# A change to a kernel

A Trainium2 kernel in raw Bass. Each change is traced through the code before it is run; then its result is given, and at the end why.

## The inputs

From the reference program:

~~~python
D_MODEL = 1024
BATCH = 1
SEQ = 512
DEPTH = 2
GRID_W = 64
CTX_LEN = 256
N_EVEN = (DEPTH + 1) // 2
N_ODD = DEPTH // 2
NORM_EPS = 1e-6
N_MOD = 6
SSD_WIDTH = D_MODEL
SSD_HEAD_DIM = 64
SSD_HEADS = SSD_WIDTH // SSD_HEAD_DIM
SSD_STATE = 128
SSD_GROUPS = 2
SSD_CONV = 3
SSD_CHUNK = 128
SSD_XBC = SSD_WIDTH + 2 * SSD_GROUPS * SSD_STATE
DT_PROJ_SCALE = 0.1
HY_WIDTH = D_MODEL
HY_SHORT = 3
HY_BANDS = 16
HY_EMB = 1 + 2 * HY_BANDS
HY_FFN = 64
HY_FAST_DECAY = 0.3
HY_SLOW_DECAY = 1.5
HY_DECAY_TARGET = 1e-2
COL_XBC = SSD_WIDTH
COL_DT = COL_XBC + SSD_XBC
COL_HY = COL_DT + 2 * SSD_HEADS
IN_COLS = COL_HY + 3 * HY_WIDTH
MIX_WIDTH = SSD_WIDTH + HY_WIDTH
ATTN_HEAD_DIM = 64
ATTN_Q_HEADS = 16
ATTN_KV_HEADS = 4
ATTN_GROUP = ATTN_Q_HEADS // ATTN_KV_HEADS
ATTN_Q_WIDTH = ATTN_Q_HEADS * ATTN_HEAD_DIM
ATTN_KV_WIDTH = ATTN_KV_HEADS * ATTN_HEAD_DIM
QKV_COLS = ATTN_Q_WIDTH + 2 * ATTN_KV_WIDTH
ATTN_SCALE = ATTN_HEAD_DIM ** -0.5
WINDOW = 128
ATTN_BLOCK = 128
~~~

The reference program's inputs, by name, type and shape:

~~~text
x: float32 [1, 512, 1024]
c: float32 [1, 1024]
ctx: float32 [1, 256, 1024]
c_ctx: float32 [1024]
ada_w: float32 [2, 1024, 6144]
ada_b: float32 [2, 6144]
norm1_g: float32 [2, 1024]
norm2_g: float32 [2, 1024]
hy_in_w: float32 [1, 1024, 5664]
ssd_conv_w: float32 [1, 3, 1536]
ssd_conv_b: float32 [1, 1536]
ssd_dt_bias: float32 [1, 2, 16]
ssd_a_log: float32 [1, 2, 16]
ssd_d: float32 [1, 16]
ssd_norm_g: float32 [1, 1024]
hy_conv_w: float32 [1, 3, 3072]
hy_conv_b: float32 [1, 3072]
hy_w1: float32 [1, 33, 64]
hy_b1: float32 [1, 64]
hy_w2: float32 [1, 64, 64]
hy_b2: float32 [1, 64]
hy_w3: float32 [1, 64, 64]
hy_b3: float32 [1, 64]
hy_w4: float32 [1, 64, 2048]
hy_freq: float32 [1, 3, 64]
hy_bias: float32 [1, 1024]
hy_out_w: float32 [1, 2048, 1024]
attn_qkv_w: float32 [1, 1024, 1536]
attn_sinks: float32 [1, 16]
attn_out_w: float32 [1, 1024, 1024]
ffn_w_in: float32 [2, 1024, 5632]
ffn_w_out: float32 [2, 2816, 1024]
final_g: float32 [1024]
~~~

## The kernel

This version passes the check below. Parts that the changes do not touch are left out, as marked.

~~~python
import concourse.bass as bass
import numpy as np
from concourse import mybir
from contextlib import ExitStack
D = 1024
LAT, CTX = 512, 256
TOK = LAT + CTX
P = 128
KT = D // P
HEADS, HD, GROUPS, STATE = 16, 64, 2, 128
XBC_BLKS = (D + 2 * GROUPS * STATE) // P
HY_FFN, HY_BANDS = 64, 16
# ... lines 13 to 18 left out
EPS = 1e-6
# ... lines 20 to 28 left out
SEGS = ((0, LAT), (LAT, TOK))
# ... lines 30 to 36 left out
VEC_W = _at
IDENT, ONES, KGTJ, KLTJ, LE, GE, ROT, MLEFT, MRIGHT = range(9)
# ... lines 39 to 51 left out
    for layer in range(2):
# ... lines 53 to 59 left out
JOBS, AT = weight_jobs()
# ... lines 61 to 64 left out
    for kind, layer, _ in JOBS:
# ... lines 66 to 80 left out
G0 = AT["out0"]
# ... lines 82 to 93 left out
class Count:
    def __init__(self, eng, sem):
        self.eng, self.sem, self.n, self.i, self.per = eng, sem, 0, None, 0
# ... lines 97 to 102 left out
    def link(self, ins):
        self.eng.wait_ge(self.sem, self.inc(ins))
# ... lines 105 to 112 left out
def build_kernel(nc, A, out):
# ... lines 114 to 119 left out
    with ctx:
        def sb(name, shape):
            return ctx.enter_context(nc.sbuf_tensor(name, shape, f32))
        def sem(name):
            return ctx.enter_context(nc.semaphore(name))
        x_at = -(-nc.sbuf_base // 32) * 32
        Xt = sb("residual", [P, KT * TOK])
        X = Xt[:, :].rearrange("p (k t) -> p k t", k=KT)
        hn_at = -(-nc.sbuf_base // 32) * 32
        HNt = sb("normed", [P, KT * TOK])
        w_at = -(-nc.sbuf_base // 32) * 32
        W = sb("weights", [P, SLOTS, JT, P])
        C = sb("consts", [P, 9, P])
        V = sb("vectors", [P, VEC_W])
        MOD = sb("mods", [P, 2, 48, 2])
        GA = sb("gains", [P, 4, KT, 2])
        CS = sb("silu_c", [P, KT, 2])
        Tt = sb("temps", [P, 4 * TOK])
        r_at = -(-nc.sbuf_base // 32) * 32
        R = sb("phase", [P, 29184])
# ... lines 140 to 142 left out
        SPU = sb("softplus_tmp", [P, 2, 192])
# ... lines 144 to 147 left out
        WDH, WDL = part("w_dt_hi", spu_at, 0, KT, 32), part("w_dt_lo", wd_at, 0, KT, 32)
        HNH0 = part("normed_first_hi", x_at, 0, KT, TOK)
# ... lines 150 to 152 left out
        HNL = part("normed_lo", hn_at, 0, KT, TOK)
# ... lines 154 to 157 left out
        HN = HNt[:, :].rearrange("p (k t) -> p k t", k=KT)
        T = Tt[:, :].rearrange("p (k t) -> p k t", k=4)
        def region(at, *dims):
            n = 1
            for d in dims:
                n *= d
            names = "abcd"[:len(dims)]
            ap = R[:, at:at + n]
            if len(dims) == 1:
                return ap
            return ap.rearrange(f"p ({' '.join(names)}) -> p {' '.join(names)}",
                                **{names[i]: dims[i] for i in range(1, len(dims))})
        def inside(base, at, *dims):
            n = 1
            for d in dims:
                n *= d
            names = "abcd"[:len(dims)]
            ap = base[:, at:at + n]
            if len(dims) == 1:
                return ap
            return ap.rearrange(f"p ({' '.join(names)}) -> p {' '.join(names)}",
                                **{names[i]: dims[i] for i in range(1, len(dims))})
        KS = region(0, 2, 6, D)
        UT = region(12288, 6, KT, P)
# ... lines 182 to 184 left out
        SD = region(17408, 2, 6, 512)
        W4 = region(23552, 2 * D)
        HF = inside(Xt, 0, 3, TOK)
        WIN = inside(HNt, 0, 6, 512)
        INV = inside(HNt, 3072, 2, 512)
# ... lines 190 to 195 stand in the diff
        ZT = inside(Xt, 2560, TOK)
        Z = region(0, KT, TOK)
        XBC = region(18432, XBC_BLKS, TOK)
        XT_ = region(6144, 6, KT, P)
        BT = region(27648, 6, 2, P)
        QT = region(0, KT, LAT)
# ... lines 202 to 208 left out
        AST = region(14336, 256)
# ... lines 210 to 216 left out
        BST = [inside(HNt, 5120, 4, P), spare[:, 1024:1536].rearrange("p (a b) -> p a b", a=4)]
        CBM = inside(HNt, 5632, 2, 2, P)
        HST = inside(Tt, 0, 2, 1024)
        DTS = inside(Tt, 2048, 1024)
        DTP = DTS[:, 0:192].rearrange("p (t h) -> p t h", t=6)
# ... lines 222 to 234 stand in the diff
        def dvec(name, base, i, step=1):
            at = i * step + (_cols[name] + base)
            return V[:, bass.ds(at, 1)] if not isinstance(at, int) else V[:, at:at + 1]
        w_loaded = [[sem(f"w_loaded{s}{b}") for b in range(2)] for s in range(SLOTS)]
        w_hi, w_lo = sem("weights_hi_ready"), sem("weights_lo_ready")
        blocks_done = sem("blocks_done")
        pair_free = [sem(f"pair_free{u}") for u in range(3)]
        a_ch, v_ch, g_ch = sem("act_order"), sem("dve_order"), sem("pool_order")
        x_in, c_in, v_in, small_in, t3_in, t4_in, win_in, rope_in = (
            sem(n) for n in ("x_in", "c_in", "v_in", "small_in", "t3_in", "t4_in", "win_in", "rope_in"))
        silu_c, mods_a, mods_b = sem("silu_c_ready"), sem("mods_a_ready"), sem("mods_b_ready")
        gains_ready = sem("gains_ready")
        names = """filter_bias filter_mm filter_arg filter_reduced filter_sin
# ... lines 248 to 250 left out
            x_stored xt_mm xt_copied dt_mm dt_abs dt_exp dt_ready dec_mm dec_ready dx_ready states_zero
            step_at step_seg step_exp step_mc step_y step_cb step_cbm step_xdt step_xde step_st step_added
            step_state step_b yz_ready yn_ready
# ... lines 254 to 260 stand in the diff
         u_ready, tp_mm, tp_copied, u_mm, u_prod, p_ready, inv_mm, g_ready,
         xs_ready, xt_mm, xt_copied, dt_mm, dta_raw, sp_exp, dt_a, dec_mm, dec_ready, dx_ready, st_zero,
         s_at, s_seg, s_exp, s_mc, s_y, s_cb, s_cbm, s_xdt, s_xde, s_st, s_yadd,
         s_stf, s_bst, yz_ready, yn_ready,
# ... lines 265 to 271 stand in the diff
            eng.wait_ge(pair_free[PLAN[gs[0]][b][0]], along([PLAN[g][b][1] + 1 for g in gs], i))
        def loops(eng, n, body, chain=None, per=0):
# ... lines 274 to 304 left out
        def _(sp):
            def load(gs, i, old):
                s = gs[0] % SLOTS
                for b in range(2):
                    if old == "steps":
                        sp.wait_ge(s_y, 4 * STEPS)
                    if old in ("product", "steps"):
                        sp.wait_ge(blocks_done, along([2 * (g - SLOTS) + 1 + b for g in gs], i))
# ... lines 313 to 316 left out
            def run(first, end, old):
                full = (end - first) // SLOTS
                def turn(i):
                    for r in range(SLOTS):
                        load([first + n * SLOTS + r for n in range(full)], i, old)
                loops(sp, full, turn)
                for g in range(first + full * SLOTS, end):
                    load([g], 0, old)
# ... lines 325 to 335 left out
        def _(pe):
            mm = pe.matmul
# ... lines 338 to 347 left out
            def tiles(gs, acc, b, n, rhs, segs, first, last, by_tile=None):
# ... lines 349 to 374 left out
            def ada(gs, i):
                for part in range(2):
                    jobs = [g + part for g in gs]
                    s = jobs[0] % SLOTS
                    for b in range(2):
                        half_ready(jobs, i, b)
                        if part == b == 0 and not (len(gs) == 1 and PAIR[gs[0]] == 0):
                            pe.wait_ge(row_copied, along([PAIR[g] for g in gs], i))
# ... lines 383 to 386 left out
                        ins.then_inc(blocks_done, 1)
            def flips(gs, i):
                pe.wait_ge(row_copied, along([PAIR[g] + 1 for g in gs], i))
                row = ROWS[PAIR[gs[-1]] >= 8]
                for q in range(4):
                    col = along([4 * JOBS[g][2] + 2 * q + 96 * JOBS[g][1] for g in gs], i)
                    dst = PS[:, 7, bass.ds(col, 2)] if not isinstance(col, int) else PS[:, 7, col:col + 2]
                    ins = mm(dst, row[0:2, q * P:q * P + P], C[0:2, IDENT, 0:2], start=True, stop=True)
                ins.then_inc(flipped, 1)
            hn = lambda k: (HNH0[:, k, :], HNL[:, k, :])
            def norm_sums(segs=SEGS):
                for k in range(KT):
                    pe.wait_ge(sq_ready, k + 1)
                    for a, b in segs:
# ... lines 401 to 410 stand in the diff
            rows = []
            def fill():
                if rows:
                    flips([rows.pop()], 0)
                if early:
                    rows.append(early.pop(0))
                    ada([rows[0]], 0)
            pe.wait_ge(small_in, 16 * 6)
            for layer in range(3):
                if layer:
                    pe.wait_ge(mlp_sin, layer)
                for a, b in SEGS:
                    if layer == 0:
                        ins = mm(PSF[0:64, a:b], W1S[0:HY_EMB, :], ZT[0:HY_EMB, a:b], start=True, stop=True)
                    else:
# ... lines 426 to 431 stand in the diff
                for t in range(6):
                    n = 6 * c + t
# ... lines 434 to 437 left out
                    for j in range(2):
                        ins = mm(PS[:, 2 * (n % 2) + j, :], HF[0:64, 2, t * P:t * P + P],
                                 W4[0:64, D * j + 512 * c:D * j + 512 * c + 512], start=True, stop=True)
                    ins.then_inc(kg_mm, 1)
                    if t % 2:
# ... lines 443 to 452 stand in the diff
                    L = LAT if lat else CTX
# ... lines 454 to 491 left out
            for c in range(2):
                for f in range(6):
# ... lines 494 to 496 left out
                    if n < 2:
                        pe.wait_ge(pair_free[n % 2], uses(n % 2, AT["x0"]))
# ... lines 499 to 528 left out
            def z_turn(i):
                gs = [AT["z"] + 3 * n for n in range(4)]
                two_blocks(gs, i, hn, between=lambda: flips([g - 2 for g in gs], i))
# ... lines 532 to 537 stand in the diff
                    pe.wait_ge(xs_ready, blk + 1)
                    if blk:
                        pe.wait_ge(xt_copied, blk)
                    for t in range(6):
                        ins = pe.transpose(TP[:, t * P:t * P + P], XBC[:, blk, t * P:t * P + P], C[:, IDENT, :])
                    ins.then_inc(xt_mm, 1)
# ... lines 544 to 565 stand in the diff
            pe.wait_ge(xt_copied, 10)
            for u in range(2):
                pe.wait_ge(pair_free[u], uses(u, AT["out0"]))
# ... lines 569 to 578 left out
            def segs(s, d, b):
# ... lines 580 to 583 left out
                mm(PS[:, 2 * r + 1, :], C[:, ONES, :], AT2[:, r, :], start=True, stop=True).then_inc(s_seg, 1)
            def heads(s, d, b):
# ... lines 586 to 592 left out
                for h in range(4 * b, 4 * b + 4):
                    hh = h - 4 * b
                    acc = PSF[64 * (h % 2):64 * (h % 2) + 64, 3072 + P * (h // 2):3072 + P * (h // 2) + P]
# ... lines 596 to 666 left out
            for t in range(6):
                acc = PSF[:, 2048 + 256 * t:2048 + 256 * t + 256] if t < 4 else PS[:, 7, 256 * (t - 4):256 * (t - 3)]
# ... lines 669 to 683 left out
            def attend(i, first):
                pe.wait_ge(at_q, i + 1)
                def scores(n):
                    b, h = divmod(n, 4)
                    lo, hi = max(b - 1, 0) * P, min(b + 2, 4) * P
# ... lines 689 to 745 left out
            pe.wait_ge(at_otlo, 16)
# ... lines 747 to 751 left out
        def _(act):
# ... lines 753 to 757 left out
            act.dma_start(V[:, 0:VEC_W - 2], A["vec"]).then_inc(v_in, 16)
# ... lines 759 to 764 left out
            act.dma_start(C[:, :, :], A["const"].rearrange("p (a b) -> p a b", a=9)).then_inc(c_in, 16)
            act.dma_start(WIN[:, :, :], A["window"][:, 0, :, :]).then_inc(win_in, 16)
            act.dma_start(BB[:, :], A["hy_bias"][0:1, 0:512].broadcast_to([P, 512])).then_inc(bias_in, 16)
            act.dma_start(C3[:, :, :], A["tab3"].rearrange("p (a b) -> p a b", a=2)).then_inc(t3_in, 16)
            act.dma_start(WD[:, :, :], A["w_dt"]).then_inc(wdt_in, 16)
# ... lines 770 to 773 left out
            def copy_row(gs, i):
                act.wait_ge(blocks_done, along([2 * g + 4 for g in gs], i))
                first = len(gs) == 1 and PAIR[gs[0]] == 0
                if not first:
                    act.wait_ge(flipped, along([PAIR[g] for g in gs], i))
                run(ROWS[PAIR[gs[-1]] >= 8][0:2, :], PS[0:2, 6, :], ACT.Copy).then_inc(row_copied, 1)
            for layer in range(3):
                act.wait_ge(mlp_mm, layer + 1)
                act.wait_ge(fb_ready, 1)
                run(HF[0:64, layer, :], PSF[0:64, 0:TOK], Id, scale=FBV[0:64, layer:layer + 1],
# ... lines 784 to 790 stand in the diff
                    act.wait_ge(kg_sd, n + 1)
                    if n:
                        act.wait_ge(ssq_added, n)
                    run(SQ2[:, :, :], SD[:, :, t, :], ACT.Square).then_inc(kg_sq, 1)
# ... lines 795 to 820 stand in the diff
                if wait:
                    wait()
                u = PLAN[gs[0]][b][0]
                apart()
                run(T[:, tbuf, :], pair(u), Id, scale=blk(wname), bias=blk(bname)).then_inc(cv_act, 1)
# ... lines 826 to 838 left out
            def copy_u(i):
                act.wait_ge(tp_mm, i + 1)
                apart()
                dst = UT[:, :, bass.ds(i, 1) if not isinstance(i, int) else slice(i, i + 1), :]
                run(dst, TP.rearrange("p (t a c) -> p t a c", t=6, a=1), ACT.Copy).then_inc(tp_copied, 1)
# ... lines 844 to 863 left out
            def z_turn(i):
                gs = [AT["z"] + 3 * n for n in range(4)]
                copy_row([g - 2 for g in gs], i)
                for b in range(2):
                    act.wait_ge(blocks_done, along([2 * g + 1 + b for g in gs], i))
                    apart()
                    blk = i * 2 + b
                    dst = Z[:, blk, :] if isinstance(blk, int) else \
                        Z[:, bass.ds(blk, 1), :].rearrange("p a b -> p (a b)")
                    run(dst, pair(b), ACT.Silu).then_inc(pair_free[b], 1)
            loops(act, 4, z_turn)
            def copy_x(blk):
                act.wait_ge(xt_mm, blk + 1)
                if blk < 8:
                    dst = XT_[:, :, blk, :]
                else:
# ... lines 880 to 885 stand in the diff
                    blk = 2 * n + b
                    def free():
                        if blk < 2:
                            act.wait_ge(g_ready, 8)
                    if blk >= 2:
                        act.wait_ge(xs_ready, blk - 1)
                    conv_first([g], 0, b, "scw", "scb", lambda nm: dvec(nm, (12 if nm == "scw" else 0), blk), b, free)
                for b in range(2):
                    blk = 2 * n + b
# ... lines 895 to 912 stand in the diff
                    apart()
                run(BST[d][:, 0:2, :], XBC[:, 8:10, bass.ds(t * P, P)], ACT.Copy)
                run(BST[d][:, 2:4, :], BT[:, bass.ds(t, 1), :, :].rearrange("p a b c -> p (a b) c"),
                    ACT.Copy).then_inc(s_bst, 1)
            def turn(s0, chunks, last):
                for d in range(2):
                    s = s0 + d
                    for b in range(4):
                        if b == 3 and not (last and d == 1):
                            place_b(s + 1, 1 - d, chunks[d + 2])
                        act.wait_ge(s_seg, s * 4 + (b + 1))
                        if not (isinstance(s, int) and s == 0 and b < 2):
                            act.wait_ge(s_y, s * 4 + (b - 1))
                        r = b % 2
                        run(LEB[:, r, :], PSF[:, 1024 * r:1024 * r + 1024], ACT.Exp).then_inc(s_exp, 1)
            place_b(0, 0, 4)
            chunk_turns(act, turn)
            for k in range(KT):
                act.wait_ge(yz_ready, k + 1)
                if k >= 2:
                    act.wait_ge(sq_mm, k - 1)
                run(T[:, k % 2, :], XBC[:, k, :], ACT.Square).then_inc(sq_ready, 1)
# ... lines 935 to 941 stand in the diff
                act.wait_ge(n_mul, KT + k + 1)
# ... lines 943 to 949 stand in the diff
                    name = f"up{layer}{half}"
                    done = FH * (2 * layer + half)
                    def up(gs, i, r):
                        act.wait_ge(blocks_done, along([2 * g + 1 for g in gs], i))
                        act.wait_ge(pair_free[1], along([PLAN[g][1][1] for g in gs], i))
                        run(T[:, 0, lo:hi], pair(0)[:, lo:hi], ACT.Silu).then_inc(pair_free[0], 1)
                        read(gs, i, 1, act)
                        apart()
                        run(at_row(HIDH, r)[:, lo:hi], T[:, 1, lo:hi], ACT.Copy).then_inc(hid_hi, 1)
# ... lines 959 to 965 stand in the diff
                w = LAT if n < 4 else TOK
                for b in range(2):
                    m = 2 * n + b
                    act.wait_ge(blocks_done, 2 * g + 1 + b)
                    if m >= 2:
                        act.wait_ge(q_done, m - 1)
                    run(T[:, b, 0:w], pair(b)[:, 0:w], ACT.Copy).then_inc(pair_free[b], 1)
            g = AT["qkv"] + 5
            act.wait_ge(blocks_done, 2 * g + 2)
            run(VT[:, 0:4, :], PSF[:, 2048:3072].rearrange("p (t c) -> p t c", t=4), ACT.Copy).then_inc(v_done, 1)
            act.wait_ge(blocks_done, 2 * g + 2)
            run(VT[:, 4:6, :], PS[:, 7, :].rearrange("p (t c) -> p t c", t=2), ACT.Copy).then_inc(v_done, 1)
            def attend(i, first):
# ... lines 979 to 985 left out
                run(AST[:, 200:204], V[:, bass.ds(at, 4)], ACT.Copy).then_inc(at_group, 1)
# ... lines 987 to 989 left out
                run(QG[:, :, :], src, ACT.Copy).then_inc(at_q, 1)
                act.wait_ge(at_group, i + 1)
                def probs(n):
# ... lines 993 to 1001 left out
                    run(PR[:, r, 0:w], PSF[:, 1024 * r + c0:1024 * r + 768], ACT.Exp, scale=ATTN_SCALE,
                        bias=AST[:, 32 + n:33 + n], accum_out=AST[:, 96 + n:97 + n]).then_inc(at_exp, 1)
                def out_copy(b):
                    act.wait_ge(at_ot, i * 4 + (b + 1))
                    apart()
                    run(OTH[:, bass.ds(i * 2, 2), b * P:b * P + P],
                        PS[:, 7, 0:256].rearrange("p (a c) -> p a c", a=2), ACT.Copy).then_inc(at_othi, 1)
# ... lines 1009 to 1015 left out
            with act.Fori(1, KV) as i:
# ... lines 1017 to 1023 stand in the diff
            TS, TT, STT = dve.tensor_scalar, dve.tensor_tensor, dve.scalar_tensor_tensor
# ... lines 1025 to 1039 left out
            def mods(layer, lo, hi):
                ab = V[:, _cols["ada_b"] + 48 * layer + lo:_cols["ada_b"] + 48 * layer + hi]
                return TT(MOD[:, layer, lo:hi, :], MODP[:, layer, lo:hi, :],
                          ab.unsqueeze(2).broadcast_to([P, hi - lo, 2]), ALU.add)
# ... lines 1044 to 1052 stand in the diff
                    n = 6 * c + t
                    if t == 0:
# ... lines 1055 to 1057 left out
                    dve.wait_ge(kg_mm, n + 1)
# ... lines 1059 to 1062 left out
                    if t in (0, 4):
                        ch.link(dve.memset(hb[0:1, :], 0.0))
                    TT(SD[:, 0, t, :], hf, hb, ALU.add)
                    TT(SD[:, 1, t, :], hf, hb, ALU.subtract).then_inc(kg_sd, 1)
# ... lines 1067 to 1073 stand in the diff
                        n = 12 * c + 2 * f + j
                        dst = KS[:, j, f, 512 * c:512 * c + 512]
                        dve.wait_ge(kd_mm, n + 1)
                        ins = TT(dst, PS[:, n % 4, :], inv, ALU.mult)
                        if j == 0:
# ... lines 1079 to 1100 stand in the diff
                    for j, (a, b) in enumerate(segs):
                        ins = TS(HN[:, k, a:b], HN[:, k, a:b], GA[:, which, k, j:j + 1],
                                 MOD[:, layer, 8 * shift + k, j:j + 1], ALU.mult, ALU.add)
# ... lines 1104 to 1109 left out
            def next_high(gs, i, b):
                if gs[-1] + 1 < len(JOBS):
                    dve.wait_ge(blocks_done, along([2 * g + 1 + b for g in gs], i))
                    split_high([SPLIT[NTH[g] + 1] for g in gs], i, b)
            dve.wait_ge(wdt_in, 16)
            dve.tensor_copy(WDH[:, :, :], WD[:, :, :]).then_inc(wdt_hi, 1)
# ... lines 1116 to 1118 left out
            dve.wait_ge(flipped, 8)
# ... lines 1120 to 1125 left out
            def conv(gs, i, b, wname, n, blk, count):
                dve.wait_ge(cv_act, count)
                p, t = pair(PLAN[gs[0]][b][0]), T[:, b, :]
                w0, w2 = blk(wname, 0), blk(wname, 2 * n)
                for w, shift in ((w0, -1), (w2, 1)):
                    for j, (lo, hi) in enumerate(SEGS):
                        a, e = (lo + 1, hi) if shift < 0 else (lo, hi - 1)
                        ins = STT(t[:, a:e], p[:, a + shift:e + shift], w, t[:, a:e], ALU.mult, ALU.add)
                    if shift < 0:
                        ch.link(ins)
                ins.then_inc(pair_free[PLAN[gs[0]][b][0]], 1)
# ... lines 1137 to 1156 left out
            for n in range(4):
# ... lines 1158 to 1162 left out
                for b in range(2):
                    j = 2 * n + b
                    dve.wait_ge(inv_mm, j + 1)
                    STT(G[:, j, 0:LAT], TP[:, 0:LAT], 1.0 / LAT, T[:, b, 0:LAT], ALU.mult, ALU.mult)
                    STT(G[:, j, LAT:TOK], TP[:, LAT:TOK], 1.0 / CTX, T[:, b, LAT:TOK], ALU.mult, ALU.mult) \
                        .then_inc(g_ready, 1)
            def z_turn(i):
# ... lines 1170 to 1190 stand in the diff
            s2, r = DTS[:, 0:192], DTS[:, 192:384]
            ch.link(TS(r, e, 2.0, None, ALU.add))
            ch.link(dve.reciprocal(r, r))
            ch.link(TT(e, e, r, ALU.mult))
            ch.link(TT(s2, e, e, ALU.mult))
            ch.link(TS(q, s2, 1.0 / 17, None, ALU.mult))
            for m in range(7, 0, -1):
                ch.link(STT(q, q, 1.0 / (2 * m + 1), s2, ALU.add, ALU.mult))
            ch.link(STT(q, q, 1.0, e, ALU.add, ALU.mult))
            ch.link(TS(raw, raw, 0.0, None, ALU.max))
# ... lines 1201 to 1206 stand in the diff
            dve.wait_ge(dx_ready, KT)
            def at(ap3, t):
                return ap3[:, bass.ds(t, 1), :].rearrange("p a b -> p (a b)")
            DECF = DEC[:, 0:96].rearrange("p (t h) -> p t h", t=6)
# ... lines 1211 to 1220 left out
            def mask_cb(s, d):
# ... lines 1222 to 1224 left out
                TT(CBM[:, d, :, :], PS[:, 5, 0:256].rearrange("p (g c) -> p g c", g=2),
                   C[:, LE if d == 0 else GE, :].unsqueeze(1).broadcast_to([P, 2, P]), ALU.mult).then_inc(s_cbm, 1)
            def weigh(s, d, t, b):
# ... lines 1228 to 1235 left out
                TT(e3, e3, ct.broadcast_to([P, 4, P]), ALU.mult).then_inc(s_mc, 1)
            def add_y(s, t, half):
                dve.wait_ge(s_y, s * 4 + (2 * half + 2))
                xs = XBC[:, 4 * half:4 * half + 4, bass.ds(t * P, P)]
                TT(xs, xs, PS[:, 6 + half, :].rearrange("p (k c) -> p k c", k=4), ALU.add).then_inc(s_yadd, 1)
# ... lines 1241 to 1287 left out
            def res(name, layer, m, segs, squares=True):
                two = name == "out1"
                lo, hi = segs[0][0], segs[-1][1]
# ... lines 1291 to 1320 left out
            def feed_forward(layer, n, segs):
                norm(n + 1, 2 * layer + 1, layer, 3, segs)
                lo, hi = segs[0][0], segs[-1][1]
# ... lines 1324 to 1343 left out
            for m in range(10):
# ... lines 1345 to 1354 left out
                dst = QT[:, m, :] if m < 8 else T[:, b, 0:LAT]
# ... lines 1356 to 1416 left out
        def _(pool):
            TT = pool.tensor_tensor
            pool.memset(vec("eps", 0), EPS).then_inc(eps_ready, 1)
            def add_ssq(c):
                for t in range(6):
                    n = 6 * c + t
                    pool.wait_ge(kg_sq, n + 1)
                    acc = SSA[:, t >= 4, :]
                    if t in (0, 4):
                        if c and t == 0:
                            pool.wait_ge(kg_ssq, 1)
                        TT(acc, SQ2[:, 0, :], SQ2[:, 1, :], ALU.add).then_inc(ssq_added, 1)
                        continue
                    pool.wait_ge(ssq_added, n)
                    TT(acc, acc, SQ2[:, 0, :], ALU.add).then_inc(g_ch, 1)
                    pool.wait_ge(g_ch, n - (c * 2 + (1 if t < 4 else 2)) + 1 - 0)
                    TT(acc, acc, SQ2[:, 1, :], ALU.add).then_inc(ssq_added, 1)
            add_ssq(0)
            pool.wait_ge(kg_free, 6)
            pool.dma_start(WIN[:, :, :], A["window"][:, 1, :, :]).then_inc(win2_in, 16)
# ... lines 1437 to 1442 stand in the diff
                    at = slice(HALF * b, HALF * b + width(gs[0], b))
                    pool.wait_ge(w_hi, along([2 * NTH[g] + b + 1 for g in gs], i))
# ... lines 1445 to 1450 left out
            def low_parts(n, segs=SEGS, high=HNH):
                lo, hi = segs[0][0], segs[-1][1]
                for k in range(KT):
                    pool.wait_ge(hn_hi, KT * n + k + 1)
                    TT(HNL[:, k, lo:hi], HN[:, k, lo:hi], high[:, k, lo:hi].bitcast(f32), ALU.subtract) \
                        .then_inc(hn_ready, 1)
            pool.wait_ge(wdt_hi, 1)
            TT(WDL[:, :, :], WD[:, :, :], WDH[:, :, :].bitcast(f32), ALU.subtract).then_inc(wdt_lo, 1)
            low([AT["uv"]], 0)
            low_parts(0, high=HNH0)
            def product(i, first):
# ... lines 1462 to 1466 left out
                TT(T[:, 2, :], T[:, 0, :], T[:, 1, :], ALU.mult).then_inc(u_ready, 1)
# ... lines 1468 to 1471 left out
            for c in range(2):
                for f in range(6):
# ... lines 1474 to 1477 left out
                    TT(ks, Tt[:, 1024:1536], Tt[:, 1536:2048], ALU.add).then_inc(p_ready, 1)
# ... lines 1479 to 1585 left out
def _layout(a):
    def tiles(w, cols):
# ... lines 1588 to 1591 left out
    for g, (kind, layer, n) in enumerate(JOBS):
# ... lines 1593 to 1627 left out
    vec = np.zeros((P, VEC_W - 2), np.float32)
# ... lines 1629 to 1666 left out
~~~

## The check

Each version is built for the chip and then run in the instruction-level simulator with its race detector on. The run must end, and the outputs must be finite and agree with the reference within bounds. A version can fail by a data race, a semaphore race, a deadlock, NaN or inf, wrong values, a read of memory that it has not written, or a refusal by the build. The simulator fills memory that was never written with NaN and refuses most reads of bytes that still belong to an earlier tile.

## Change 1, to the kernel above

~~~diff
--- before.py
+++ after.py
@@ -190,6 +190,7 @@
         BB = inside(HNt, 4096, 512)
         SQ2 = inside(HNt, 4608, 2, 512)
         SSA = Tt[:, 1024:2048].rearrange("p (a c) -> p a c", a=2)
+        KR = [inside(Xt, 5120, 16), inside(Xt, 5136, 16)]
         W1S = inside(Xt, 2304, 64)
         WS = inside(Xt, 2368, 2, 64)
         FBV = inside(Xt, 2496, 9)
@@ -222,13 +223,15 @@
         DTA = DTS[:, 192:384].rearrange("p (t h) -> p t h", t=6)
         DEC = DTS[:, 384:768]
         SPT = DTS[:, 768:960]
-        ROWS = [inside(HNt, 5632, 512), inside(Tt, 2304, 512)]
+        ROWS = [inside(HNt, 5632, 512), region(23552, 512)]
         PS = ctx.enter_context(nc.psum_tensor("psum", [P, 8, 512], f32))
         PSF = PS[:, :, :].rearrange("p b c -> p (b c)")
         def pair(u):
             return PSF[:, 1024 * u:1024 * u + TOK]
         TP = PSF[:, 2048:2048 + TOK]
         NP = PSF[:, 3072:3072 + TOK]
+        NS = PS[:, 7, 256:268]
+        RS = [T[:, 2, 0:12], T[:, 2, 16:28]]
         MODP = PS[:, 7, 0:192].rearrange("p (l b c) -> p l b c", l=2, b=48)
         def vec(name, n, w=1):
             return V[:, _cols[name] + n:_cols[name] + n + w]
@@ -254,7 +257,7 @@
             q_rot q_done k_done v_done
             at_q at_s at_neg at_sink at_exp at_pt at_ptc at_pv at_o at_ot at_otc
             fin_ready out_done eps_ready win2_in bias2_in at_group
-            wdt_in wdt_hi wdt_lo row_copied flipped sums_ready norm_summed hn_hi hid_hi hid_ready ssq_added mixed_hi mixed_lo at_othi at_otlo"""
+            n_rec n_spread kg_rec kg_spread inv_ready sq_order wdt_in wdt_hi wdt_lo row_copied flipped sums_ready norm_summed hn_hi hid_hi hid_ready ssq_added mixed_hi mixed_lo at_othi at_otlo"""
         (fb_ready, mlp_mm, mlp_arg, mlp_red, mlp_sin,
          kg_mm, kg_free, kg_sd, kg_sq, kg_ssq, kg_root, kg_ord, kd_mm, kd_ev, bias_in,
          sq_ready, sq_mm, n_sqrt, n_mul, hn_ready, cv_act,
@@ -265,7 +268,7 @@
          q_rot, q_done, k_done, v_done,
          at_q, at_s, at_neg, at_sinkexp, at_exp, at_pt, at_ptc, at_pv, at_o, at_ot, at_otc,
          fin_ready, out_done, eps_ready, win2_in, bias2_in, at_group,
-         wdt_in, wdt_hi, wdt_lo, row_copied, flipped, sums_ready, n_summed, hn_hi, hid_hi, hid_ready, ssq_added, mix_hi, mix_lo, at_othi, at_otlo) = (sem(n) for n in names.split())
+         n_rec, n_spread, kg_rec, kg_spread, inv_ready, sq_order, wdt_in, wdt_hi, wdt_lo, row_copied, flipped, sums_ready, n_summed, hn_hi, hid_hi, hid_ready, ssq_added, mix_hi, mix_lo, at_othi, at_otlo) = (sem(n) for n in names.split())
         def at_row(ap, k):
             return ap[:, bass.ds(k, 1), :].rearrange("p a b -> p (a b)")
         def read(gs, i, b, eng):
@@ -401,10 +404,17 @@
                         ins = mm(NP[:, a:b], C[:, ONES, :], T[:, k % 2, a:b], start=k == 0, stop=k == KT - 1)
                     ins.then_inc(sq_mm, 1)
             def norm_sum(n, segs=SEGS):
+                tiles = segs[-1][1] // P
                 pe.wait_ge(sums_ready, n + 1)
-                for a, b in segs:
-                    ins = mm(NP[:, a:b], C[:, ONES, :], T[:, 3, a:b], start=True, stop=True)
+                for t in range(tiles):
+                    ins = mm(NS[:, 2 * t:2 * t + 2], T[:, 3, t * P:t * P + P], C[:, ONES, 0:2],
+                             start=True, stop=True)
                 ins.then_inc(n_summed, 1)
+                pe.wait_ge(n_rec, n + 1)
+                for t in range(tiles):
+                    ins = mm(NP[:, t * P:t * P + P], RS[1][:, 2 * t:2 * t + 1].broadcast_to([P, P]),
+                             C[:, IDENT, :], start=True, stop=True)
+                ins.then_inc(n_spread, 1)
             pe.wait_ge(c_in, 16)
             pe.wait_ge(silu_c, 1)
             early = list(range(AT["ada_a"], AT["uv"], 2))
@@ -426,6 +436,7 @@
                         ins = mm(PSF[0:64, a:b], WS[0:64, layer - 1, :], HF[0:64, layer - 1, a:b],
                                  start=True, stop=True)
                 ins.then_inc(mlp_mm, 1)
+                fill()
             pe.wait_ge(mlp_sin, 3)
             pe.wait_ge(t3_in, 16)
             for c in range(2):
@@ -443,10 +454,16 @@
                         fill()
                 pe.wait_ge(ssq_added, 6 * (c + 1))
                 if c:
-                    pe.wait_ge(kg_root, 1)
-                for j in range(2):
-                    ins = mm(PS[:, 4 + j, :], C[:, ONES, :], SSA[:, j, :], start=True, stop=True)
+                    pe.wait_ge(inv_ready, 1)
+                for q in range(8):
+                    ins = mm(PS[:, 4, 2 * q:2 * q + 2], SSA[:, q // 4, P * (q % 4):P * (q % 4) + P],
+                             C[:, ONES, 0:2], start=True, stop=True)
                 ins.then_inc(kg_ssq, 1)
+                pe.wait_ge(kg_rec, c + 1)
+                for q in range(8):
+                    ins = mm(PSF[:, 2048 + P * q:2048 + P * q + P],
+                             KR[1][:, 2 * q:2 * q + 1].broadcast_to([P, P]), C[:, IDENT, :], start=True, stop=True)
+                ins.then_inc(kg_spread, 1)
                 for f in range(6):
                     lat = f < 4
                     ts = range(4) if lat else range(4, 6)
@@ -532,6 +549,15 @@
                 ada([g + 1 for g in gs], i)
             loops(pe, 4, z_turn)
             pe.wait_ge(g_ready, 8)
+            pe.wait_ge(wdt_lo, 1)
+            for t in range(6):
+                acc = PS[:, 4, 32 * t:32 * t + 32]
+                for k in range(KT):
+                    h, l = HNH0[:, k, t * P:t * P + P], HNL[:, k, t * P:t * P + P]
+                    mm(acc, h, WDH[:, k, :], start=k == 0, stop=False)
+                    mm(acc, h, WDL[:, k, :], start=False, stop=False)
+                    ins = mm(acc, l, WDH[:, k, :], start=False, stop=k == KT - 1)
+            ins.then_inc(dt_mm, 1)
             def transposes_x(n):
                 for b in range(2):
                     blk = 2 * n + b
@@ -544,22 +570,16 @@
             for n in range(6):
                 two_blocks([AT["xbc"] + n], 0, hn,
                            between=None if n else lambda: flips([AT["xbc"] - 2], 0))
+                if n == 1:
+                    pe.wait_ge(dta_raw, 1)
                 if n:
                     transposes_x(n - 1)
-            pe.wait_ge(wdt_lo, 1)
-            for t in range(6):
-                acc = PS[:, 6, 32 * t:32 * t + 32]
-                for k in range(KT):
-                    h, l = HNH0[:, k, t * P:t * P + P], HNL[:, k, t * P:t * P + P]
-                    mm(acc, h, WDH[:, k, :], start=k == 0, stop=False)
-                    mm(acc, h, WDL[:, k, :], start=False, stop=False)
-                    ins = mm(acc, l, WDH[:, k, :], start=False, stop=k == KT - 1)
-            ins.then_inc(dt_mm, 1)
-            pe.wait_ge(dt_a, 1)
-            for d in range(2):
-                mm(PS[:, 6, 192 * 0 + 96 * d:96 * d + 96].rearrange("p (t h) -> p t h", t=6),
-                   C[:, KGTJ if d == 0 else KLTJ, :], DTA[:, :, 16 * d:16 * d + 16], start=True, stop=True)
-            mm(PS[:, 6, 192:384], C[:, ONES, :], DTS[:, 192:384], start=True, stop=True).then_inc(dec_mm, 1)
+                if n == 2:
+                    pe.wait_ge(dt_a, 1)
+                    for d in range(2):
+                        mm(PS[:, 6, 192 * 0 + 96 * d:96 * d + 96].rearrange("p (t h) -> p t h", t=6),
+                           C[:, KGTJ if d == 0 else KLTJ, :], DTA[:, :, 16 * d:16 * d + 16], start=True, stop=True)
+                    mm(PS[:, 6, 192:384], C[:, ONES, :], DTS[:, 192:384], start=True, stop=True).then_inc(dec_mm, 1)
             pe.wait_ge(xs_ready, 12)
             pe.wait_ge(dec_ready, 1)
             pe.wait_ge(mods_b, 1)
@@ -784,7 +804,8 @@
                     bias=FBV[0:64, 6 + layer:7 + layer]).then_inc(mlp_arg, 1)
                 act.wait_ge(mlp_red, layer + 1)
                 run(HF[0:64, layer, :], HF[0:64, layer, :], ACT.Sin).then_inc(mlp_sin, 1)
-            early = 0
+                copy_row([AT["ada_a"] + 2 * layer], 0)
+            early = 3
             for c in range(2):
                 for t in range(6):
                     n = 6 * c + t
@@ -795,26 +816,26 @@
                     if t % 2 and early < 8:
                         copy_row([AT["ada_a"] + 2 * early], 0)
                         early += 1
+                act.wait_ge(kg_ssq, c + 1)
+                run(KR[0], PS[:, 4, 0:16], ACT.Sqrt, scale=0.5, bias=vec("eps", 0)).then_inc(kg_root, 1)
+                act.wait_ge(kg_spread, c + 1)
                 if c:
-                    act.wait_ge(kg_mm, 12)
                     act.dma_start(X[:, :, :], A["xT"]).then_inc(x_in, 16)
-                act.wait_ge(kg_ssq, c + 1)
-                if c:
                     act.wait_ge(kd_ev, 12)
-                run(INV[:, :, :], PS[:, 4:6, :], ACT.Sqrt, scale=0.5, bias=vec("eps", 0)).then_inc(kg_root, 1)
-                while early < 6 * (c + 1) and early < 8:
+                run(INV[:, :, :], PS[:, 4:6, :], ACT.Copy).then_inc(inv_ready, 1)
+                while early < 8:
                     copy_row([AT["ada_a"] + 2 * early], 0)
                     early += 1
-            def root(n, segs=SEGS):
-                lo, hi = segs[0][0], segs[-1][1]
-                run(T[:, 2, lo:hi], NP[:, lo:hi], ACT.Sqrt, scale=1.0 / D, bias=vec("eps", 0)).then_inc(n_sqrt, 1)
+            def root(segs=SEGS):
+                n = 2 * segs[-1][1] // P
+                run(RS[0][:, 0:n], NS[:, 0:n], ACT.Sqrt, scale=1.0 / D, bias=vec("eps", 0)).then_inc(n_sqrt, 1)
             def high_parts(muls, segs=SEGS, high=HNH):
                 lo, hi = segs[0][0], segs[-1][1]
                 for k in range(KT):
                     act.wait_ge(n_mul, muls + k + 1)
                     run(high[:, k, lo:hi], HN[:, k, lo:hi], ACT.Copy).then_inc(hn_hi, 1)
             act.wait_ge(n_summed, 1)
-            root(0)
+            root()
             high_parts(0, high=HNH0)
             def conv_first(gs, i, b, wname, bname, blk, tbuf, wait=None):
                 act.wait_ge(blocks_done, along([2 * g + 1 + b for g in gs], i))
@@ -880,6 +901,9 @@
                     dst = BT[:, :, blk - 8, :]
                 run(dst, TP.rearrange("p (t c) -> p t c", t=6), ACT.Copy).then_inc(xt_copied, 1)
             copy_row([AT["xbc"] - 2], 0)
+            act.wait_ge(dta_raw, 1)
+            run(SPU[:, 1, :], SPU[:, 0, :], ACT.Exp, scale=-1.0).then_inc(sp_exp, 1)
+            run(vec("alog", 0, 32), vec("alog", 0, 32), ACT.Exp).then_inc(sp_exp, 1)
             for n in range(6):
                 g = AT["xbc"] + n
                 for b in range(2):
@@ -895,18 +919,15 @@
                     read([g], 0, b, act)
                     run(XBC[:, blk, :], T[:, b, :], ACT.Silu).then_inc(xs_ready, 1)
                 if n:
-                    copy_x(2 * n - 2)
-                    copy_x(2 * n - 1)
-            act.wait_ge(dt_mm, 1)
+                    for k in (2 * n - 2, 2 * n - 1):
+                        copy_x(k)
+                        if k < KT:
+                            run(XBC[:, k, :], XBC[:, k, :], ACT.Copy, scale=vec("dskip", k)).then_inc(dx_ready, 1)
+                if n == 3:
+                    act.wait_ge(dec_mm, 1)
+                    run(DEC, PS[:, 6, 0:384], ACT.Exp).then_inc(dec_ready, 1)
+            act.wait_ge(blocks_done, 2 * G0)
             act.dma_start(X[:, :, :], A["xT"]).then_inc(x_in, 16)
-            act.wait_ge(dta_raw, 1)
-            run(SPU[:, 1, :], SPU[:, 0, :], ACT.Exp, scale=-1.0).then_inc(sp_exp, 1)
-            run(vec("alog", 0, 32), vec("alog", 0, 32), ACT.Exp).then_inc(sp_exp, 1)
-            act.wait_ge(dec_mm, 1)
-            run(DEC, PS[:, 6, 0:384], ACT.Exp).then_inc(dec_ready, 1)
-            for k in range(KT):
-                act.wait_ge(xt_mm, 10)
-                run(XBC[:, k, :], XBC[:, k, :], ACT.Copy, scale=vec("dskip", k)).then_inc(dx_ready, 1)
             def place_b(s, d, t):
                 if not (isinstance(s, int) and s < 2):
                     act.wait_ge(s_st, s * 2 - 2)
@@ -935,7 +956,7 @@
                 if k < 4:
                     run(YGH[:, 1, k, :], G[:, k, :], ACT.Copy).then_inc(mix_hi, 1)
             act.wait_ge(sq_mm, KT)
-            root(1)
+            run(T[:, 2, :], NP, ACT.Sqrt, scale=1.0 / D, bias=vec("eps", 0)).then_inc(n_sqrt, 1)
             for k in range(4, KT):
                 run(YGH[:, 1, k, :], G[:, k, :], ACT.Copy).then_inc(mix_hi, 1)
             for k in range(KT):
@@ -943,7 +964,7 @@
                 run(YGH[:, 0, k, :], XBC[:, k, :], ACT.Copy).then_inc(mix_hi, 1)
             def feed_forward(layer, n, segs):
                 act.wait_ge(n_summed, n + 1)
-                root(n + 1, segs)
+                root(segs)
                 high_parts(KT * (n + 1), segs)
                 lo, hi = segs[0][0], segs[-1][1]
                 for half in range(2):
@@ -959,7 +980,7 @@
                     job_turns(act, name, FH, up, peel=1)
             feed_forward(0, 1, SEGS)
             act.wait_ge(n_summed, 3)
-            root(3)
+            root()
             high_parts(3 * KT)
             for n in range(5):
                 g = AT["qkv"] + n
@@ -1017,7 +1038,7 @@
                 attend(i, False)
             feed_forward(1, 3, (SEGS[0],))
             act.wait_ge(n_summed, 5)
-            root(5, (SEGS[0],))
+            root((SEGS[0],))
         @block.vector
         def _(dve):
             ch = Count(dve, v_ch)
@@ -1044,9 +1065,9 @@
             def gains(which, layer, m, name):
                 g = vec(name, 8 * layer, 8).unsqueeze(2).broadcast_to([P, KT, 2])
                 return STT(GA[:, which, :, :], MOD[:, layer, 8 * m:8 * m + 8, :], 1.0, g, ALU.add, ALU.mult)
-            def add_squares(x, lo, hi, tmp=2):
-                ch.link(TT(T[:, tmp, lo:hi], x[:, lo:hi], x[:, lo:hi], ALU.mult))
-                return TT(T[:, 3, lo:hi], T[:, 3, lo:hi], T[:, tmp, lo:hi], ALU.add)
+            def add_squares(x, lo, hi):
+                ch.link(TT(T[:, 2, lo:hi], x[:, lo:hi], x[:, lo:hi], ALU.mult))
+                return TT(T[:, 3, lo:hi], T[:, 3, lo:hi], T[:, 2, lo:hi], ALU.add)
             hf, hb = Tt[:, 0:512], Tt[:, 512:1024]
             for c in range(2):
                 for t in range(6):
@@ -1067,7 +1088,8 @@
                     dve.wait_ge(kg_sd, n + 1)
                 dve.wait_ge(kg_root, c + 1)
                 dve.wait_ge(bias2_in if c else bias_in, 16)
-                ch.link(dve.reciprocal(INV[:, :, :], INV[:, :, :]))
+                dve.reciprocal(KR[1], KR[0]).then_inc(kg_rec, 1)
+                dve.wait_ge(inv_ready, c + 1)
                 for f in range(6):
                     inv = INV[:, f >= 4, :]
                     for j in range(2):
@@ -1079,22 +1101,14 @@
                             ch.link(ins)
                             ins = TT(dst, dst, BB[:, :], ALU.add)
                         ins.then_inc(kd_ev, 1)
-                    if c and f == 1:
-                        dve.wait_ge(x_in, 16)
-                        ch.link(dve.memset(T[:, 3, :], 0.0))
-                    if c and f >= 2:
-                        for k in (2 * f - 4, 2 * f - 3):
-                            ins = add_squares(X[:, k, :], 0, TOK, 0)
-                            if k < KT - 1:
-                                ch.link(ins)
-                            else:
-                                ins.then_inc(sums_ready, 1)
             def norm(n, which=None, layer=0, shift=0, segs=SEGS, last=False):
                 lo, hi = segs[0][0], segs[-1][1]
                 dve.wait_ge(n_sqrt, n + 1)
-                ch.link(dve.reciprocal(T[:, 3, lo:hi], T[:, 2, lo:hi]))
+                c = 2 * hi // P
+                dve.reciprocal(RS[1][:, 0:c], RS[0][:, 0:c]).then_inc(n_rec, 1)
+                dve.wait_ge(n_spread, n + 1 if n == 0 else n)
                 for k in range(KT):
-                    ch.link(TT(HN[:, k, lo:hi], X[:, k, lo:hi], T[:, 3, lo:hi], ALU.mult))
+                    ch.link(TT(HN[:, k, lo:hi], X[:, k, lo:hi], NP[:, lo:hi], ALU.mult))
                     if last:
                         TS(HN[:, k, lo:hi], HN[:, k, lo:hi], vec("fin", k), None, ALU.mult).then_inc(fin_ready, 1)
                         continue
@@ -1170,21 +1184,9 @@
                 for b in range(2):
                     next_high([AT["z"] + 3 * n for n in range(4)], i, b)
             loops(dve, 4, z_turn)
-            dve.wait_ge(flipped, 24)
-            mods(0, 16, 48)
-            mods(1, 16, 48).then_inc(mods_b, 1)
-            dve.wait_ge(mods_b, 1)
-            gains(1, 0, 4, "n2").then_inc(pair_free[2], 1)
-            gains(2, 1, 1, "n1")
-            gains(3, 1, 4, "n2").then_inc(gains_ready, 1)
-            for n in range(6):
-                for b in range(2):
-                    if n < 5:
-                        next_high([AT["xbc"] + n], 0, b)
-                    conv([AT["xbc"] + n], 0, b, "scw", 12, lambda nm, o: dvec(nm, o, 2 * n + b), 24 + 2 * n + b + 1)
             dve.wait_ge(dt_mm, 1)
             raw, e, q = SPT, SPU[:, 1, :], SPU[:, 0, :]
-            ch.link(TT(raw.rearrange("p (t h) -> p t h", t=6), PS[:, 6, 0:192].rearrange("p (t h) -> p t h", t=6),
+            ch.link(TT(raw.rearrange("p (t h) -> p t h", t=6), PS[:, 4, 0:192].rearrange("p (t h) -> p t h", t=6),
                        vec("dtb", 0, 32).unsqueeze(1).broadcast_to([P, 6, 32]), ALU.add))
             STT(q, raw, -1.0, raw, ALU.mult, ALU.max).then_inc(dta_raw, 1)
             dve.wait_ge(sp_exp, 2)
@@ -1201,6 +1203,18 @@
             ch.link(STT(DTS[:, 0:192], q, 2.0, raw, ALU.mult, ALU.add))
             STT(DTA[:, :, :], DTP[:, :, :], -1.0, vec("alog", 0, 32).unsqueeze(1).broadcast_to([P, 6, 32]),
                 ALU.mult, ALU.mult).then_inc(dt_a, 1)
+            dve.wait_ge(flipped, 24)
+            mods(0, 16, 48)
+            mods(1, 16, 48).then_inc(mods_b, 1)
+            dve.wait_ge(mods_b, 1)
+            gains(1, 0, 4, "n2").then_inc(pair_free[2], 1)
+            gains(2, 1, 1, "n1")
+            gains(3, 1, 4, "n2").then_inc(gains_ready, 1)
+            for n in range(6):
+                for b in range(2):
+                    if n < 5:
+                        next_high([AT["xbc"] + n], 0, b)
+                    conv([AT["xbc"] + n], 0, b, "scw", 12, lambda nm, o: dvec(nm, o, 2 * n + b), 24 + 2 * n + b + 1)
             dve.wait_ge(st_zero, 1)
             dve.wait_ge(dec_ready, 1)
             dve.wait_ge(xt_copied, 10)
@@ -1437,6 +1451,16 @@
             pool.wait_ge(kd_ev, 12)
             pool.dma_start(BB[:, :], A["hy_bias"][0:1, 512:1024].broadcast_to([P, 512])).then_inc(bias2_in, 16)
             add_ssq(1)
+            pool.wait_ge(x_in, 16)
+            pool.wait_ge(kg_sd, 12)
+            for k in range(KT):
+                dst = T[:, 0 if k else 3, :]
+                TT(dst, X[:, k, :], X[:, k, :], ALU.mult).then_inc(sq_order, 1)
+                pool.wait_ge(sq_order, max(2 * k, 1))
+                if k:
+                    TT(T[:, 3, :], T[:, 3, :], T[:, 0, :], ALU.add).then_inc(sq_order, 1)
+                    pool.wait_ge(sq_order, 2 * k + 1)
+            pool.memset(vec("eps", 1), EPS).then_inc(sums_ready, 1)
             def low(gs, i, halves=(0, 1)):
                 s = gs[0] % SLOTS
                 for b in halves:
~~~

### Trace

1. The diff, in order:
 - KR: two [P,16] views at Xt 5120 and 5136.
 - ROWS[1] moves from Tt 2304 to region 23552. NS is bank 7, columns 256:268. RS is T[:,2,0:12] and T[:,2,16:28].
 - Six new semaphores, in the same order in both lists.
 - PE `norm_sum`: token sums into NS, then a spread of the reciprocal into NP (banks 6 and 7).
 - PE: `fill()` in each MLP layer; filter sums into bank 4, columns 0:16, spread into banks 4 and 5.
 - PE: the dt product goes before xbc, in bank 4; dec matmuls at n == 2 in bank 6.
 - ACT: row copies, KR root, INV copy, short root, earlier softplus exps, in-loop dskip and DEC, X load behind `blocks_done`.
 - DVE: short reciprocals, norm from NP, squares removed, softplus before the xbc convolutions.
 - Pool: squares of X, then `sums_ready`.

2. KR in Xt. Named neighbours are HF 0:2304, W1S, WS, FBV and ZT up to 3328; KR starts at 5120. The old X load waited only for `kg_mm` 12, so Xt held nothing needed after the filter matmuls. Does the new load overwrite KR while it is read? It follows `act.wait_ge(kg_spread, c + 1)` with c = 1, after PE read KR[1]; DVE read KR[0] before `kg_rec`. For c = 1, ACT rewrites KR[0] after passing `kg_spread` 1, which follows `kg_rec` 1. DVE rewrites KR[1] after `inv_ready` 1, which follows `kg_spread` 1. Closed.

3. Filter sums. q = 0 takes SSA[:,0,0:128] into bank 4 columns 0:2; q = 7 takes SSA[:,1,384:512] into columns 14:16. Spread q writes PSF 2048+128q, ending at 3072, matching INV's [2,512]. With stationary r broadcast and identity moving, out[m,n] = r[n], which is what is needed. Spread q = 0 overwrites columns 0:16 only after `kg_rec`, which follows ACT's root. For c = 1 PE waits `inv_ready` 1, so ACT has left banks 4 and 5. ACT rewrites INV after `kd_ev` 12. Pool's SSA reuse still waits `kg_ssq` 1, posted after the SSA reads. No hole here.

4. Does moving `fill` deadlock? Layer 0: PE posts `mlp_mm` 1, then ada pair 0. ACT does arg and Sin, then copies row 0. Layer 1: PE waits `mlp_sin` 1, posts, flips pair 0 (row 0 copied), adas pair 1. ACT's row 1 needs `flipped` 1, posted before ada 1. Layer 2 is alike. The c = 0 t-loop fills pairs 3, 4, 5, as ACT with `early = 3`. ACT then copies 6 and 7 within c = 0. The fills in the f loop are left out; the old bound `early < 6 * (c + 1)` shows three fills there, as the t-loop gives only three of six. They run flips 5 and ada 6, flips 6 and ada 7, then flips 7. Counts agree, and ACT posts `inv_ready` before it copies those rows.

5. Pool squares. k = 0: increment to 1, wait 1. k = 1: product to 2, wait 2; add to 3, wait 3. k = 7: product to 14, add to 15, wait 15. Each reuse of T[:,0] is behind the previous add. T[:,0] is under hf and hb; `kg_sd` 12 covers their last DVE use. T[:,3] starts at 2304, beyond SSA's end at 2048. X is read after `x_in` 16. The memset of `vec("eps", 1)` follows the last wait; the vector load stops at VEC_W - 2, which leaves two columns, so a second eps column is consistent; its definition is left out. Pool's earlier work, `ssq_added` 12, precedes these waits, so `kg_spread` 2 and the load can be reached.

6. Norm indices. `norm(0)` waits `n_spread` 1. The mixer norm uses `n_sqrt` 2 with the full root and no spread. `norm(2)` waits `n_sqrt` 3 and `n_spread` 2, from `norm_sum(1)`, which waits `n_rec` 2, the second short reciprocal. `norm(5)` waits `n_sqrt` 6 and `n_spread` 5. Consistent. NS takes 12 columns at 768 tokens and 8 at 512, equal to `2 * hi // P`. The matmul writes fp32 PSUM and the DVE product has one PSUM input, as the Trainium skill's PSUM page allows.

7. NP is now read by DVE through eight products. Can another engine touch banks 6 or 7 then? ACT's root on NS finishes before `n_rec`, hence before the spread. Projections use pairs 0 to 2, banks 0 to 5. Ada (bank 6), flips (bank 7) and V tiles come after a projection that needs every hn k, thus after DVE's k = 7. The next `norm_sum` needs sums of a later residual. MODP also lies under NP columns; the old `norm_sum` wrote those too, after `sums_ready` that DVE posted before `dve.wait_ge(flipped, 8)`, so that code needed a wait on the modulation reads. That PE line is left out. Nothing printed breaks it.

8. RS lies in T[:,2]. Squares and `product` use T[:,2] later: DVE passes `n_spread` first, and `product` follows hn-dependent blocks which PE issues after the spread. Closed by PE order and these waits.

9. ROWS[1] at 23552:24064. W4 is there but ends with `kg_mm` 12; SD ends at 23552. XBC covers it at blocks 6 and 7, written at n = 3; the last flip of a row is in n = 0's `between`. The hidden regions cannot be checked. The move is needed: SPT and DEC lie in T[:,3], where the row was.

10. Early dt. Bank 4 was TP; `g_ready` 8 precedes, so DVE is out. `wdt_lo` 1 covers WDL and, through `wdt_hi`, WDH. Each of six groups opens and closes in turn. SPU aliases WDH; DVE's first q write follows `dt_mm`, ACT's e write follows `dta_raw`. TP transposes first run at n = 1 after `dta_raw` 1, so bank 4 is released.

11. Cycle check there. DVE's last z `next_high` split xbc 0 already. ACT copies the last row, waits `dta_raw`, posts `sp_exp` 2, and DVE reaches `dt_a`; none needs xbc. Xbc 0 runs its flips, giving `flipped` 24, then DVE splits xbc 1. At n = 2 PE finds `dt_a` and posts `dec_mm` before n = 3, where ACT waits. Bank 6 is free, its last row copied before that flip. No cycle.

12. In-loop dskip. `copy_x(k)` waits `xt_mm` k + 1, so PE's transposes of XBC block k are complete before ACT scales it. n = 4 covers 6 and 7, so `dx_ready` reaches 8. T[:,0] and T[:,1] of the convolutions are disjoint from DTS at 2048 up.

13. The second X load overwrites HNH0. `act.wait_ge(blocks_done, 2 * G0)` covers all xbc blocks and, earlier on PE, dt. BST in HNt is behind the same wait.

14. One exposure: `dt_a` and `dec_ready` no longer imply that xbc is finished. Printed consumers wait explicitly: PE on `xs_ready` 12 and `xt_copied` 10, DVE on `xt_copied` 10, `dx_ready` and `st_zero`. Pool's lines that clear HST over T[:,0:2] are left out.

15. Forecast: no printed line gives a fault. The riskiest new access is DVE's long read of NP beside PE writes to banks 6 and 7, closed by `dve.wait_ge(n_spread, ...)` and the hn dependence of what follows. The residual risk is a hidden Pool wait that leaned on late `dt_a`. The version is expected to pass.

Verdict before the run: it passes the check (chance of passing: 71 in 100).

### Result

The version failed with a data race.

~~~text
RaceCondition: Single-core race (core 0)
READ(phase) without proper synchronization with prior op WRITE(phase) which is Activation instruction #155, but this READ is only synchronized with Activation instructions through #154.
Prior Instruction I-8930 : ACT Activation wait:S[xt_mm]>=10 out=[dt.float32@phase_set+27776:[[29184, 128], [256, 6], [1, 128]]] in=[dt.float32@psum_set+2048:[[4096, 128], [1, 768]], 0, 1, 0] func=ActivationFunctionType.Copy  update:S[xt_copied]++1
Current Instruction I-8934 : ACT Activation out=[dt.float32@normed_set+5376:[[6144, 128], [1, 256]]] in=[dt.float32@phase_set+28672:[[29184, 128], [1, 256]], 0, 1, 0] func=ActivationFunctionType.Copy  update:S[step_b]++1
~~~

## Trying a fix

ACT instruction #155, I-8930, is `copy_x(9)`: it waits `xt_mm` 10 and writes BT's second group from phase 27776. I-8934 is the second copy in `place_b(0, 0, 4)`: it reads BT tile 4, 27648 + 4 * 256 = 28672, into BST[0] at normed 5120 + 256 = 5376. Both run on ACT, and no wait between them counts copy 9. PE waited `xt_copied` 9 before the transpose that gave `xt_mm` 10, so ACT is ordered through copy 8, #154, only. `act.wait_ge(blocks_done, 2 * G0)` adds nothing, because PE posts the last xbc blocks before `transposes_x(4)`. Change 1 removed the softplus, DEC and dskip work, with its waits, between the copies and `place_b`; likely that separated them before. A repair can make ACT wait for `xt_copied` 10 before `place_b`. The waits of PE and DVE on that count do not order ACT. The moved dskip reads are ordered through `xs_ready` and `xt_mm`.

~~~diff
--- before.py
+++ after.py
@@ -947,4 +947,5 @@
                         r = b % 2
                         run(LEB[:, r, :], PSF[:, 1024 * r:1024 * r + 1024], ACT.Exp).then_inc(s_exp, 1)
+            act.wait_ge(xt_copied, 10)
             place_b(0, 0, 4)
             chunk_turns(act, turn)
~~~

Exactly ten `copy_x` calls post `xt_copied`, so the wait for 10 needs copy 9 complete, and every BT write then precedes `place_b`. The ten increments stand earlier in ACT's own stream and depend on nothing after the wait, so it cannot deadlock. No count or space changes. The remaining risk is a second race that this one hid, chiefly Pool's left-out clearing of HST over the convolution buffers, or a left-out reader that leaned on the late `dt_a` or `dec_ready`. Chance of passing: 77 in 100.

The patched version passed the check.

The run confirms that waiting for the tenth copy before `place_b(0, 0, 4)` is enough, and that this race hid no second fault that the check reports; the patched version was not run on a chip. The patch cures the fault and keeps every part of the change. It gives up only the overlap of copy 9 with `place_b(0, 0, 4)`. "likely that separated them before" needs no guess for the `DEC` wait, which is printed; the softplus wait, `dta_raw` 1, and the dskip wait, `xt_mm` 10, gave no such order.

## Why change 1 failed

The rule, from the message, is that a same-engine read needs synchronization with the earlier write; ACT's program order does not supply it.

Before the change, ACT issued both `sp_exp` activations after the copies. DVE waited for `sp_exp` 2 and raised `dt_a`, PE then raised `dec_mm`, and ACT waited for that. This round trip came back only after copy 9.

Chip harm is unclear: the Trainium skill's VectorE page measures stale reads for consecutive operations, ScalarE's accumulator output included, but here another ACT copy intervenes.

The trace in hindsight. Step 14 went wrong. It saw that "`dt_a` and `dec_ready` no longer imply that xbc is finished", then looked at consumers on PE and DVE, and noted Pool's lines as left out. ACT is a consumer too, and its program order was silently taken as enough.

Step 13 looked at `place_b` only for its destination: "BST in HNt is behind the same wait". That wait covers PE's blocks, not ACT's copies.

The diff showed it: the removed ACT lines between the last `copy_x` and `place_b` included `act.wait_ge(dec_mm, 1)`, which PE could raise only after ACT's later `sp_exp`. The one printed wait now there, on `blocks_done`, does not follow `copy_x(9)`.

Step 15's "no printed line gives a fault" falls with step 14: both copies, and the lack of a wait between them, are printed. Its residual risk, a hidden Pool wait, did not show in the patched version's run.

Step 9 also gives a loose reason: the old row was Tt 2304:2816, over the end of `DTA` and all of `DEC`; `SPT` is in T[:,3] too, but starts at 2816, outside the row. `DEC` is written only at n == 3, after the last flip at n = 0, so of these views it is `DTA` that made the move needed: DVE now writes it after `sp_exp` 2, with no wait on the flip that reads the row.

To carry over. When a change moves or removes a cross-engine round trip, list the same-engine write and read pairs it used to separate, and check that the read still comes after an explicit drain of that engine, or after a wait that can pass only once the last write is complete, directly or through another engine.
